# A change to a kernel

A Trainium2 kernel in Tile for eight cores. Each change is traced through the code before it is run; then its result is given, and at the end why.

## The inputs

From the reference program:

~~~python
D_MODEL = 1024
BATCH = 1
SEQ = 2048
DEPTH = 1
GRID_W = 64
CTX_LEN = 256
N_MIXERS = 2
N_A_LAYERS = (DEPTH + N_MIXERS - 1) // N_MIXERS
N_B_LAYERS = DEPTH // N_MIXERS
EPS = 1e-6
HG_EXPAND = 128
HG_HEADS = D_MODEL // HG_EXPAND
HG_DK = HG_EXPAND
HG_DV = D_MODEL // HG_HEADS
HG_F = HG_HEADS * HG_DK
CHUNK = 64
D_RNN = D_MODEL
LRU_BLOCKS = 4
LRU_BW = D_RNN // LRU_BLOCKS
LRU_CONV_W = 4
LRU_C = 8.0
D_FF = 2816
FFN_CONV_W = 3
kernel_name = "hybrid_hgrn2_rglru_convffn_prefix_dit"
_drawn_inputs = setup_float32
def setup_float32(seed: int = 0) -> dict:
    key = jax.random.key(0)
    ks = iter(jax.random.split(key, 32))
    nrm = lambda shape, s: jax.random.normal(next(ks), shape, jnp.float32) * s
    D = D_MODEL
    a0 = jax.random.uniform(next(ks), (N_B_LAYERS, 2, D_RNN), jnp.float32, 0.9, 0.999)
    sig = a0 ** (1.0 / LRU_C)
    lam = jnp.log(sig) - jnp.log1p(-sig)
    return {
        "x": nrm((BATCH, SEQ, D), 1.0),
        "c": nrm((BATCH, D), 1.0),
        "ctx": nrm((BATCH, CTX_LEN, D), 1.0),
        "c_ctx": nrm((D,), 1.0),
        "w_ada": nrm((DEPTH, D, 6 * D), D ** -0.5),
        "b_ada": nrm((DEPTH, 6 * D), 0.02),
        "norm_g": 1.0 + nrm((DEPTH, 2, D), 0.02),
        "hg_w_in": nrm((N_A_LAYERS, D, 5 * D), D ** -0.5),
        "hg_lb_logits": nrm((N_A_LAYERS + 1, 2, HG_F), 0.1),
        "hg_gnorm": 1.0 + nrm((N_A_LAYERS, HG_DV), 0.02),
        "hg_w_out": nrm((N_A_LAYERS, D, D), D ** -0.5),
        "lru_w_in": nrm((N_B_LAYERS, D, 2 * D_RNN), D ** -0.5),
        "lru_conv_w": nrm((N_B_LAYERS, LRU_CONV_W, D_RNN), LRU_CONV_W ** -0.5),
        "lru_conv_b": nrm((N_B_LAYERS, D_RNN), 0.02),
        "lru_wa": nrm((N_B_LAYERS, 2, LRU_BLOCKS, LRU_BW, LRU_BW), LRU_BW ** -0.5),
        "lru_ba": nrm((N_B_LAYERS, 2, D_RNN), 0.02),
        "lru_wx": nrm((N_B_LAYERS, 2, LRU_BLOCKS, LRU_BW, LRU_BW), LRU_BW ** -0.5),
        "lru_bx": nrm((N_B_LAYERS, 2, D_RNN), 0.02),
        "lru_lambda": lam,
        "lru_w_out": nrm((N_B_LAYERS, D_RNN, D), D_RNN ** -0.5),
        "ffn_w_up": nrm((DEPTH, D, 2 * D_FF), D ** -0.5),
        "ffn_conv_w": nrm((DEPTH, FFN_CONV_W, 2 * D_FF), FFN_CONV_W ** -0.5),
        "ffn_conv_b": nrm((DEPTH, 2 * D_FF), 0.02),
        "ffn_w_down": nrm((DEPTH, D_FF, D), D_FF ** -0.5),
        "final_g": 1.0 + nrm((D,), 0.02),
    }
def setup_float32(seed=0):
    import zlib
    import numpy as np
    out = dict(_drawn_inputs(seed))
    spreads = {}
    factors = {'ctx': 8.0,
     'c_ctx': 6.804,
     'norm_g': 3.368,
     'hg_lb_logits': 8.0,
     'hg_gnorm': 4.748,
     'ffn_conv_b': 5.261,
     'final_g': 2.82}
    for name, (base, spread) in spreads.items():
        noise = np.random.default_rng([zlib.crc32(name.encode()), seed]).standard_normal(out[name].shape)
        drawn = base * np.exp(spread * noise) if base else spread * noise
        out[name] = __import__('jax').numpy.asarray(drawn.astype(out[name].dtype))
    for name, factor in factors.items():
        out[name] = (out[name] * factor).astype(out[name].dtype)
    return out
def setup_inputs():
    return {k: jnp.asarray(v).astype(jnp.bfloat16) for k, v in setup_float32(0).items()}
~~~

## The kernel

This version passes the check below. Parts that the changes do not touch are left out, as marked.

~~~python
import numpy as np
from contextlib import ExitStack
from concourse import mybir
import concourse.bass as bass
from concourse.libnrt import PhysicalAddress, get_dma_mask_from_physical
from concourse.replica_groups import logical_to_physical_core_id
from concourse.masks import make_identity
AF = mybir.ActivationFunctionType
ALU = mybir.AluOpType
F32 = mybir.dt.float32
BF = mybir.dt.bfloat16
U16 = mybir.dt.uint16
D = 1024
KT = 8
NB = 4
C = 64
FF = 2816
NF = 22
EPS = 1e-6
GROUPS = [list(range(8))]
O_WOUT = 0
O_Q0 = 16384
O_OSRC = 40960
O_XT = 49280
O_HB = 53440
O_HC = 78016
O_WIN = 90304
O_Q1 = 53440
O_Q2 = 78016
O_ST = 100544
O_Q3 = 100544
O_WDN = 121024
O_TMP = 159424
O_WADA = 188448
O_H2 = 166080
O_AV = 170240
O_LAT = 181504
O_CT = 189696
FG = [(0, 6), (6, 6), (12, 5), (17, 5)]
BO = (0, -1, 1, 2, 3)
LNEXP = "natural_log_exp_and_others"
def input_shard_spec():
    return {}
def kernel(tc, ins, outs):
    nc = tc.nc
    pe, act, dve, pool, sp = nc.tensor, nc.scalar, nc.vector, nc.gpsimd, nc.sync
    out = outs[0]
    es = ExitStack()
    with es:
        def spool(name, bufs=1, **kw):
            return es.enter_context(tc.sbuf_pool(name=name, bufs=bufs, **kw))
        pid = sp.partition_id()
        cst = spool("cst")
        mp = spool("main")
        class Reg:
            def __init__(self, base):
                self.o = base
            def tile(self, shape, dt, name):
                n = 1
                for q in shape[1:]:
                    n *= q
                n *= 2 if dt in (BF, U16) else 4
                n = (n + 31) // 32 * 32
                t = mp.tile(shape, dt, name=name, offset=self.o, bufs=1, tag=name)
                self.o += n
                return t
        class Rot:
            def __init__(self, base, specs, bufs=2):
                self.m, self.nb = {}, {}
                for nm, nb, *bf in specs:
                    self.m[nm] = (base, nb)
                    self.nb[nm] = bf[0] if bf else bufs
                    base += nb * self.nb[nm]
                self.end = base
            def tile(self, shape, dt, name, tag=None):
                o, nb = self.m[tag or name]
                return mp.tile(shape, dt, name=name, offset=o, bufs=self.nb[tag or name],
                               tag="rot_" + (tag or name))
        ident = cst.tile([128, 128], BF, name="ident")
        make_identity(nc, ident[:])
        ones = cst.tile([128, 128], BF, name="ones")
        pool.memset(ones[:], 1.0)
        epst = cst.tile([128, 1], F32, name="epst")
        pool.memset(epst[:], EPS)
        half = cst.tile([128, 1], F32, name="half")
        pool.memset(half[:], -0.5)
        DDPOOL = True
        apid = act.partition_id()
        ep = Reg(O_TMP)
        epw = Reg(O_WADA)
        eq = Reg(O_Q0)
        wr = Reg(O_WIN)
        xt = ep.tile([128, 2, D], BF, name="xt")
        xv = ins["x"][0].rearrange("(j r t) d -> j r t d", j=NB, r=8)
        for j in range(NB):
            sp.dma_start(out=xt[(j % 2) * 64:(j % 2) * 64 + 64, j // 2, :],
                         in_=xv[j, bass.ds(pid, 1), :, :].rearrange("o t d -> (o t) d"))
        vc = cst.tile([16, 128], BF, name="vc")
        act.dma_start(out=vc[0:8, :], in_=ins["c"].rearrange("o (k p) -> (o k) p", p=128))
        act.dma_start(out=vc[8:16, :], in_=ins["c_ctx"].rearrange("(k p) -> k p", p=128))
        wada = epw.tile([128, KT, 256], BF, name="wada")
        wadb = epw.tile([128, KT, 512], BF, name="wadb")
        wada_v = ins["w_ada"][0].rearrange("(k p) n -> p k n", p=128)
        act.dma_start(out=wada[:], in_=wada_v[:, :, bass.ds(apid * 256, 256)])
        ct = ep.tile([32, D], BF, name="ct")
        sp.dma_start(out=ct[:], in_=ins["ctx"][0].rearrange("(r t) d -> r t d", r=8)[bass.ds(pid, 1), :, :]
                     .rearrange("o t d -> (o t) d"))
        win = wr.tile([128, KT, 5, 128], BF, name="win")
        win_v = ins["hg_w_in"][0].rearrange("(k p) (s h n) -> s p k h n", p=128, s=5, h=8)
        def load_win(s):
            return sp.dma_start(out=win[:, :, s, :],
                                in_=win_v[s][:, :, bass.ds(pid, 1), :].rearrange("p k o n -> p k (o n)"))
        load_win(1)
        load_win(2)
        v1 = cst.tile([80, 128], BF, name="v1")
# ... lines 116 to 120 left out
        sp.dma_start(out=v1[64:68, :], in_=lbv[bass.ds(pid, 1), :, :].rearrange("o a p -> (o a) p"))
        ps_es = ExitStack()
        pp = ps_es.enter_context(tc.psum_pool(name="pp", bufs=1))
        def after(dmas, inst):
            for d_ in dmas:
                tc.add_manual_dep(d_.ins, inst.ins.name,
                                  mybir.DependencyInfo(mybir.DependencyClass.Sync, mybir.DependencyReason.DATA),
                                  reason="order of the loads")
        act.preload_act_table_set(LNEXP)
        cps = pp.tile([128, 16], BF, name="cps", tag="tp", bufs=1)
        pe.transpose(cps[:], vc[:], ident[0:16, 0:16])
        cf = cst.tile([128, 16], F32, name="cf")
        dve.tensor_copy(out=cf[:], in_=cps[:])
        ce = cst.tile([128, 16], F32, name="ce")
# ... lines 135 to 137 left out
        csil = cst.tile([128, 16], BF, name="csil")
        dve.tensor_tensor(out=csil[:], in0=cf[:], in1=ce[:], op=ALU.mult)
        cs_v = csil[:].rearrange("p (s k) -> p k s", s=2)
        sq = ep.tile([128, D], BF, name="sq")
        sq2 = ep.tile([128, D], BF, name="sq2")
        ss = cst.tile([128, 3], F32, name="ss")
        rs = cst.tile([128, 3], F32, name="rs")
        xs = ep.tile([128, 2, D], BF, name="xs")
        cs = ep.tile([32, D], BF, name="cs")
        hs = ep.tile([128, NB, KT, C], BF, name="hs")
        hcs = ep.tile([128, KT, 32], BF, name="hcs")
        def norm_col(i, n):
            act.activation(out=rs[0:n, i:i + 1], in_=ss[0:n, i:i + 1], func=AF.Ln, scale=1.0 / D, bias=epst[0:n, :])
            act.activation(out=rs[0:n, i:i + 1], in_=rs[0:n, i:i + 1], func=AF.Exp, scale=-0.5)
        for i in range(2):
# ... lines 153 to 159 left out
            t = pp.tile([128, KT, 128], BF, name=f"xps{i}", tag="xp", bufs=1)
# ... lines 161 to 168 left out
        cxps = pp.tile([128, KT, 32], BF, name="cxps", tag="xp", bufs=1)
# ... lines 170 to 172 left out
        vps = pp.tile([128, 80], BF, name="vps", tag="tp", bufs=1)
        pe.transpose(vps[:, 0:69], v1[0:69, :], ident[0:69, 0:69])
        vec = cst.tile([128, 80], F32, name="vec")
        dve.tensor_copy(out=vec[:, 0:69], in_=vps[:, 0:69])
        gainv = vec[:, 68:69]
        msend = cst.tile([128, 6, 2], F32, name="msend")
        mrec1 = cst.tile([128, 8, 2, 2], F32, name="mrec1")
        mrec2 = cst.tile([128, 8, 4, 2], F32, name="mrec2")
        mps = pp.tile([128, 6, 2], F32, name="mps", tag="pj", bufs=4)
# ... lines 182 to 191 left out
        hb = [hp.tile([128, KT, 8, C], BF, name=f"hb{j}") for j in range(3)]
        hc = hp.tile([128, KT, 8, 32], BF, name="hc")
        hb.append(hp.tile([128, KT, 8, C], BF, name="hb3"))
# ... lines 195 to 202 left out
        shb = cst.tile([128, 2, KT], BF, name="shb")
        a1 = cst.tile([128, 2, KT], F32, name="a1")
# ... lines 205 to 209 left out
        after([load_win(s) for s in (0, 4)], a1i)
        after([sp.dma_start(out=wadb[:], in_=wada_v[:, :, bass.ds(pid * 512 + 2048, 512)])], a1i)
        xl = eq.tile([128, 2, D], BF, name="xl")
        sp.dma_start(out=xl[:], in_=ins["x"][0].rearrange("(r i p) d -> r p i d", r=8, p=128)[bass.ds(pid, 1)]
                     .rearrange("o p i d -> p (o i) d"))
        xh = eq.tile([2, D], BF, name="xh")
        sp.dma_start(out=xh[0:1, :], in_=ins["x"][0][bass.ds((pid * 256 + 2047) % 2048, 1), :])
        sp.dma_start(out=xh[1:2, :], in_=ins["x"][0][bass.ds((pid * 256 + 256) % 2048, 1), :])
        hmt = np.ones((8, 128, 2), np.float32)
        hmt[0, :, 0] = 0.0
        hmt[7, :, 1] = 0.0
        hmd = nc.inline_tensor(hmt, name="halo_mask")
        hm = cst.tile([128, 2], F32, name="hm")
        after([sp.dma_start(out=hm[:], in_=hmd[bass.ds(pid, 1), :, :].rearrange("o p t -> p (o t)"))], a1i)
        cw = cst.tile([88, 2, 128], BF, name="cw")
        cwv = ins["ffn_conv_w"][0].rearrange("t (m p) -> t m p", p=128)
        after([sp.dma_start(out=cw[0:44, 0, :], in_=cwv[0])], a1i)
        after([sp.dma_start(out=cw[44:88, 0, :], in_=cwv[1])], a1i)
        after([sp.dma_start(out=cw[0:44, 1, :], in_=cwv[2])], a1i)
        after([sp.dma_start(out=cw[44:88, 1, :], in_=ins["ffn_conv_b"][0].rearrange("(m p) -> m p", p=128))], a1i)
        fgb = cst.tile([128, D], BF, name="fgb")
        after([sp.dma_start(out=fgb[:], in_=ins["final_g"][:].partition_broadcast(128))], a1i)
        wout = Reg(O_WOUT).tile([128, KT, D], BF, name="wout")
        wout_v = ins["hg_w_out"][0].rearrange("(k p) n -> p k n", p=128)
        wup_v = ins["ffn_w_up"][0].rearrange("(k p) (s n) -> p s k n", p=128, s=2)
        wupq = [Reg(o).tile([128, 2, KT, n * 128], BF, name=f"wup{i}") for i, (o, (f0, n)) in
                enumerate(zip((O_Q0, O_Q1, O_Q2, O_Q3), FG))]
        wdn = Reg(O_WDN).tile([128, NF, D], BF, name="wdn")
        wdn_v = ins["ffn_w_down"][0].rearrange("(k p) n -> p k n", p=128)
        def load_up(i):
            f0, n = FG[i]
            r = []
            for s_ in range(2):
                for k in range(0, KT, 4):
                    r.append(sp.dma_start(out=wupq[i][:, s_, k:k + 4, :], in_=wup_v[:, s_, k:k + 4, f0 * 128:(f0 + n) * 128]))
            return r
        lm = cst.tile([128, 8], F32, name="lm")
# ... lines 247 to 251 left out
        lb = cst.tile([128, 2], F32, name="lb")
        omlb = cst.tile([128, 2], F32, name="omlb")
        nomlb = cst.tile([128, 2], F32, name="nomlb")
# ... lines 255 to 259 left out
        scm = Reg(O_OSRC + 6144).tile([128, 512], BF, name="scm")
        pool.memset(scm[:], 1.0)
        pool.memset(scm[:].rearrange("p (c t) -> p c t", t=C)[:, :, 0:1], 0.0)
        msk = []
        for d in range(2):
            mt = cst.tile([128, 4, 128], BF, name=f"msk{d}")
            pool.memset(mt[:], 1.0)
            for hf in range(2):
                blk = mt[hf * 64:hf * 64 + 64, :, :]
                own = blk[:, :, hf * 64:hf * 64 + 64]
                oth = blk[:, :, (1 - hf) * 64:(1 - hf) * 64 + 64]
                pool.memset(oth, 0.0)
                if d == 0:
                    pool.affine_select(out=own, in_=own, pattern=[[0, 4], [1, 64]], compare_op=ALU.is_ge,
                                       fill=0.0, base=0, channel_multiplier=-1)
                else:
                    pool.affine_select(out=own, in_=own, pattern=[[0, 4], [-1, 64]], compare_op=ALU.is_ge,
                                       fill=0.0, base=0, channel_multiplier=1)
            msk.append(mt)
# ... lines 279 to 284 left out
        E0 = cst.tile([128, 2, 36], F32, name="E0")
        E1T = cst.tile([128, 2, 36], F32, name="E1T")
        GAM = cst.tile([128, 2, 36], F32, name="GAM")
        vt = [st.tile([128, 2, 128], BF, name="vc_t")] + [st.tile([128, 4, 128], BF, name=f"vt{j}") for j in range(NB)]
        E1 = [[None] * NB for _ in range(2)]
        sbf = st.tile([128, 2, 32, 128], BF, name="sbf")
        sT = [[st.tile([128, 4, 128], BF, name=f"sT{d}{i}") for i in range(2)] for d in range(2)]
        kel = [kelr.tile([128, 512], BF, name=f"kel{d}") for d in range(2)]
        for d in range(2):
            pool.memset(kel[d][:], 0.0)
            for i in range(2):
                pool.memset(sT[d][i][:], 0.0)
        osr = Reg(O_OSRC)
        g1 = cst.tile([128, KT], F32, name="g1")
        sh2 = cst.tile([128, KT], F32, name="sh2")
        a2 = cst.tile([128, KT], F32, name="a2")
        g2 = cst.tile([128, KT], F32, name="g2")
        cwt = cst.tile([128, 4, 44], F32, name="cwt")
        xT = Reg(O_XT).tile([128, KT, 258], BF, name="xT")
        g2d = Reg(O_WADA + 4096).tile([128, KT, 128], BF, name="g2d")
        g2b = cst.tile([128, D], BF, name="g2b")
        LT = {}
        def qg_mm():
            bps2 = LT["b"] = pp.tile([128, 8], F32, name="bps2", tag="xp", bufs=1)
            for s, col in ((0, 0), (4, 4)):
                for k in range(KT):
                    pe.matmul(bps2[:, col:col + 1], lhsT=win[:, k, s, :], rhs=shb[:, 0, k:k + 1],
                              start=(k == 0), stop=(k == KT - 1))
        def qg_scale():
            for s, col in ((0, 0), (4, 4)):
                dve.tensor_copy(out=biv[:, col:col + 1], in_=LT["b"][:, col:col + 1])
                for k in range(KT):
                    dve.tensor_scalar(out=win[:, k, s, :], in0=win[:, k, s, :], scalar1=a1[:, 0, k:k + 1], scalar2=None,
                                      op0=ALU.mult)
        def mods_late():
            mps2 = LT["m"] = pp.tile([128, 6, 2], F32, name="mps2", tag="xp", bufs=1)
            for m in range(2, 6):
                for k in range(KT):
                    pe.matmul(mps2[:, m, :], lhsT=wadb[:, k, (m - 2) * 128:(m - 1) * 128], rhs=cs_v[:, k, :],
                              start=(k == 0), stop=(k == KT - 1))
        def mods_send():
            dve.tensor_copy(out=msend[:, 2:6, :], in_=LT["m"][:, 2:6, :])
            with tc.collective(replica_groups=GROUPS, shared_outs=[mrec2[:]], sems=1, stream="m") as cc:
                inc = cc.remote_dma_broadcast_einops(mrec2[:], msend[:, 2:6, :], remote_sem=cc.sems[0],
                                                     repeat="R P M F -> S P R M F")
                cc.wait_inc(cc.sems[0], inc, acquire=[mrec2[:]])
        def g2_vec():
            m2 = mrec2[:].rearrange("p r m s -> p (r m) s")
            dve.tensor_tensor(out=g1[:], in0=m2[:, 0:8, 0], in1=vec[:, 32:40], op=ALU.add)
            dve.tensor_tensor(out=sh2[:], in0=m2[:, 8:16, 0], in1=vec[:, 40:48], op=ALU.add)
            dve.tensor_tensor(out=a2[:], in0=m2[:, 16:24, 0], in1=vec[:, 48:56], op=ALU.add)
            dve.scalar_tensor_tensor(out=a2[:], in0=a2[:], scalar=1.0, in1=vec[:, 8:16], op0=ALU.add, op1=ALU.mult)
            dve.tensor_tensor(out=g2[:], in0=m2[:, 24:32, 0], in1=vec[:, 56:64], op=ALU.add)
            for k in range(KT):
                dve.tensor_scalar(out=g2d[:, k, :], in0=ident[:], scalar1=g2[:, k:k + 1], scalar2=None, op0=ALU.mult)
        def g2_mm(hh):
            t = LT["g", hh] = pp.tile([128, 512], F32, name="g2p", tag="xp", bufs=1)
            pe.matmul(t[:], lhsT=ones[:], rhs=g2d[:, 4 * hh:4 * hh + 4, :], start=True, stop=True)
        def g2_cp(hh):
            dve.tensor_copy(out=g2b[:, hh * 512:hh * 512 + 512], in_=LT["g", hh][:])
        def x_t(i):
            t = LT["x", i] = pp.tile([128, KT, 128], BF, name="xtp", tag="xp", bufs=1)
            for k in range(KT):
                pe.transpose(t[:, k, :], xl[:, i, k * 128:(k + 1) * 128], ident[:])
        def x_tc(i):
            dve.tensor_copy(out=xT[:, :, 1 + 128 * i:129 + 128 * i], in_=LT["x", i][:])
        def x_halo():
            t = LT["h"] = pp.tile([128, KT, 2], BF, name="xtp2", tag="tp", bufs=1)
            for k in range(KT):
                pe.transpose(t[:, k, :], xh[:, k * 128:(k + 1) * 128], ident[0:2, 0:2])
        def x_halo_c():
            dve.tensor_copy(out=xT[:, :, 0:258:257], in_=LT["h"][:])
        def conv_vec(i):
            t = LT["c", i] = pp.tile([128, 88], BF, name="cwp", tag="tp", bufs=1)
            pe.transpose(t[:], cw[:, i, :], ident[0:88, 0:88])
        def conv_vec_c(i):
            dve.tensor_copy(out=cwt[:, 2 * i:2 * i + 2, :].rearrange("p a m -> p (a m)"), in_=LT["c", i][:])
        ms = es.enter_context(ExitStack())
        ms.enter_context(tc.manual_schedule(engines={mybir.EngineType.Activation, mybir.EngineType.PE,
                                                     mybir.EngineType.DVE, mybir.EngineType.Pool}))
        bps = pp.tile([128, 8], F32, name="bps", tag="pj", bufs=4)
        biv = cst.tile([128, 8], F32, name="biv")
        def bias_col(s, which, col):
            for k in range(KT):
                pe.matmul(bps[:, col:col + 1], lhsT=win[:, k, s, :], rhs=shb[:, which, k:k + 1],
                          start=(k == 0), stop=(k == KT - 1))
        wc = Reg(O_OSRC).tile([128, KT, 3, 128], BF, name="wc")
# ... lines 372 to 380 left out
        vbp = pp.tile([1, 2, 128], F32, name="vbp", tag="tp", bufs=1)
        vbr = cst.tile([1, 2, 128], BF, name="vbr")
# ... lines 383 to 386 left out
        for k in range(KT):
            pool.tensor_scalar(out=wc[:, k, 2, :], in0=win[:, k, 3, :], scalar1=a1[:, 1, k:k + 1], scalar2=0.0,
                               op0=ALU.mult, op1=ALU.add)
            dve.tensor_scalar(out=win[:, k, 3, :], in0=win[:, k, 3, :], scalar1=a1[:, 0, k:k + 1], scalar2=None,
                              op0=ALU.mult)
        after([sp.dma_start(out=wout[:, k:k + 4, :], in_=wout_v[:, k:k + 4, :]) for k in (0, 4)], a1i)
# ... lines 393 to 395 left out
        GRP = ((0, -1), (1, 2), (3,))
        NPH = 2 * len(GRP) + 2
        grp_of = {b: i for i, g_ in enumerate(GRP) for b in g_}
        res = {"pj": 4, "tp": 1, "u": 1, "xp": 1, "sg": 6, "kk": 4, "bb": 3, "e2": 2, "kec": 2, "q_": 2, "S0": 5, "S1": 5,
               "ktf": 3}
        class Op:
            def __init__(self, eng, cost, fn, deps=(), acq=None, rel=(), ph=None, ready=0.0, bias=0.0):
                self.eng, self.cost, self.fn, self.deps = eng, cost, fn, [d_ for d_ in deps if d_ is not None]
                self.acq, self.rel, self.ph, self.ready, self.bias = acq, list(rel), ph, ready, bias
                self.readers = 0
                for o in self.rel:
                    o.readers += 1
                self.end = None
                ops.append(self)
        BOL = [(b, d) for b in BO for d in range(2)]
        ARR = {0: 26.0, -1: 27.6, 1: 30.6, 2: 33.6, 3: 36.5}
        T = {}
        M, SGO, KKO, LNO, SCO, DDO, E0O, E2O, EEO, KEO, TPO, KTO = ({} for _ in range(12))
        VO, VCO, UO, GMO = {}, {}, {}, {}
        SB_O = {}
        def w_of(b, d):
            return (lambda k: wc[:, k, d, :]) if b < 0 else (lambda k: win[:, k, 1 + d, :])
        def dims(b):
            n = 256 if b < 0 else 512
            return n, n // C
        def mm512(key, name, w, h, n=512):
            ps = pp.tile([128, 512], F32, name=name, tag="pj", bufs=4)
            for k in range(KT):
                pe.matmul(ps[:, 0:n], lhsT=w(k), rhs=h[:, k, :, :], start=(k == 0), stop=(k == KT - 1))
            T[key] = ps
        def f_m(b, d):
            mm512(("z", b, d), "zps", w_of(b, d), hc if b < 0 else hb[b], dims(b)[0])
        def f_s(b, d):
            n = dims(b)[0]
            sg = T["sg", b, d] = tmp.tile([128, 512], F32, name="sg")
            bc = (5 if b < 0 else 1) + d
            act.activation(out=sg[:, 0:n], in_=T["z", b, d][:, 0:n], func=AF.Sigmoid, bias=biv[:, bc:bc + 1])
        def f_kk(b, d):
            n = dims(b)[0]
            kk = T["kk", b, d] = kkr.tile([128, 512], BF, name="kk")
            pool.tensor_scalar(out=kk[:, 0:n], in0=T["sg", b, d][:, 0:n], scalar1=nomlb[:, d:d + 1],
                               scalar2=omlb[:, d:d + 1], op0=ALU.mult, op1=ALU.add)
        def f_ln(b, d):
            n = dims(b)[0]
            sg = T["sg", b, d]
            act.activation(out=sg[:, 0:n], in_=sg[:, 0:n], func=AF.Ln, scale=omlb[:, d:d + 1], bias=lb[:, d:d + 1])
        def f_scan(b, d):
            n = dims(b)[0]
            lf = T["sg", b, d]
            bb = T["bb", b, d] = tmp.tile([128, 512], F32, name="bb")
            r = slice(None, None, 1 if d == 0 else -1)
            dve.tensor_tensor_scan(out=bb[:, 0:n][:, r], data0=scm[:, 0:n], data1=lf[:, 0:n][:, r], initial=0.0,
                                   op0=ALU.mult, op1=ALU.add)
        def views(b, d):
            n, nch = dims(b)
            ref, last = (C // 2, C - 1) if d == 0 else (C - 1 - C // 2, 0)
            return (T["bb", b, d][:, 0:n].rearrange("p (c t) -> p c t", t=C),
                    T["sg", b, d][:, 0:n].rearrange("p (c t) -> p c t", t=C), ref, last, nch)
        def f_dd(b, d):
            b3, d3, ref, last, nch = views(b, d)
            pool.tensor_tensor(out=d3, in0=b3, in1=b3[:, :, ref:ref + 1].to_broadcast([128, nch, C]), op=ALU.subtract)
        def f_e0(b, d):
            b3, d3, ref, last, nch = views(b, d)
            act.activation(out=E0[:, d, pos(b, d):pos(b, d) + nch], in_=b3[:, :, ref], func=AF.Exp)
        def f_e2(b, d):
            b3, d3, ref, last, nch = views(b, d)
            n = dims(b)[0]
            e2 = T["e2", b, d] = tmp.tile([128, 512], BF, name="e2")
            act.activation(out=e2[:, 0:n], in_=T["sg", b, d][:, 0:n], func=AF.Exp, scale=-1.0)
            act.activation(out=E1T[:, d, pos(b, d):pos(b, d) + nch], in_=d3[:, :, last], func=AF.Exp)
        def f_ee(b, d):
            ee = E1[d][b] = st.tile([128, 512], BF, name=f"qe_{d}_{b}")
            act.activation(out=ee[:], in_=T["sg", b, d][:], func=AF.Exp)
        def f_ke(b, d):
            n = dims(b)[0]
            ke = st.tile([128, 512], BF, name=f"ke_{d}_{b}") if b >= 0 else tmp.tile([128, 256], BF, name="kec")
            dve.tensor_tensor(out=ke[:, 0:n], in0=T["kk", b, d][:, 0:n], in1=T["e2", b, d][:, 0:n], op=ALU.mult)
            T["ke", b, d] = ke
        def f_tp(b, d):
            tp = T["tp", b, d] = pp.tile([128, 4, 128], BF, name="tp", tag="tp", bufs=1)
            for i in range(dims(b)[0] // 128):
                pe.transpose(tp[:, i, :], T["ke", b, d][:, i * 128:(i + 1) * 128], ident[:])
        def f_kt(b, d, eng):
            n4 = dims(b)[0] // 128
            if d == 0:
                kt = mp.tile([128, 4, 128], BF, name=f"kt_{d}_{b}", tag="ktf", bufs=3, offset=ktf)
            else:
                kt = st.tile([128, n4, 128], BF, name=f"kt_{d}_{b}")
            (dve.tensor_copy if eng == "DVE" else act.copy)(out=kt[:, 0:n4, :], in_=T["tp", b, d][:, 0:n4, :])
            T["kt", b, d] = kt
        def f_v(b):
            h = hc if b < 0 else hb[b]
            ps = pp.tile([128, 4, 128], F32, name="vps2", tag="pj", bufs=4)
            g = 4 if b < 0 else 2
            for i in range(dims(b)[0] // 128):
                pe.matmul(ps[:, i, :], lhsT=ones[0:1, :], rhs=vbr[0:1, 1 if b < 0 else 0, :], start=True, stop=False)
                for k in range(KT):
                    w = wc[:, k, 2, :] if b < 0 else win[:, k, 3, :]
                    pe.matmul(ps[:, i, :], lhsT=h[:, k, i * g:(i + 1) * g, :].rearrange("p r t -> p (r t)"), rhs=w,
                              start=False, stop=(k == KT - 1))
            T["v", b] = ps
        def f_vc(b):
            n4 = dims(b)[0] // 128
            act.copy(out=vt[b + 1][:, 0:n4, :], in_=T["v", b][:, 0:n4, :])
        def f_u(b, d):
            ue = pp.tile([128, 4, 128], F32, name="ue", tag="ue")
            uo = pp.tile([128, 4, 128], F32, name="uo", tag="uo")
            kt, v_ = T["kt", b, d], vt[b + 1]
            for i in range(dims(b)[1] // 2):
                pe.matmul(ue[:, i, :], lhsT=kt[0:64, i, :], rhs=v_[0:64, i, :], start=True, stop=True)
                pe.matmul(uo[:, i, :], lhsT=kt[64:128, i, :], rhs=v_[64:128, i, :], start=True, stop=True)
            T["u", b, d] = (ue, uo)
        def f_gam(b, d):
            lo, hi = pos(b, d), pos(b, d) + dims(b)[1]
            step = -1 if d == 0 else 1
            if b < 0:
                lo, hi = (lo + 1, hi) if d == 0 else (lo, hi - 1)
            dve.tensor_tensor(out=GAM[:, d, lo:hi], in0=E0[:, d, lo:hi], in1=E1T[:, d, lo + step:hi + step], op=ALU.mult)
        def f_sbf(b, d, c, eng, prev):
            p = pos(b, d) + c
            step = -1 if d == 0 else 1
            o, i = sbf[:, d, b * 8 + c, :], T["S", prev][:]
            if eng == "Pool":
                pool.tensor_scalar(out=o, in0=i, scalar1=E1T[:, d, p + step:p + step + 1], scalar2=E0[:, d, p:p + 1],
                                   op0=ALU.mult, op1=ALU.mult)
            elif eng == "ACT":
                act.mul(out=o, in_=i, mul=GAM[:, d, p:p + 1])
            else:
                dve.tensor_scalar(out=o, in0=i, scalar1=GAM[:, d, p:p + 1], scalar2=None, op0=ALU.mult)
        def f_st(b, d, c, prev, key):
            u = T["u", b, d][c % 2][:, c // 2, :]
            s2 = T["S", key] = mp.tile([128, 128], F32, name="S", tag=f"S{d}", bufs=5, offset=O_ST + 2560 * d)
            if prev is None:
                dve.tensor_copy(out=s2[:], in_=u)
            else:
                p = pos(b, d) + c
                dve.scalar_tensor_tensor(out=s2[:], in0=T["S", prev][:], scalar=GAM[:, d, p:p + 1], in1=u,
                                         op0=ALU.mult, op1=ALU.add)
        def f_q(b):
            mm512(("q", b), "qps", lambda k: win[:, k, 0, :], hb[b])
        def f_qs(b):
            sg = T["qs", b] = tmp.tile([128, 512], BF, name="sgq", tag="sg")
            act.activation(out=sg[:], in_=T["q", b][:], func=AF.Sigmoid, bias=biv[:, 0:1])
        def f_qq(b):
            q_ = T["q_", b] = tmp.tile([128, 512], BF, name="q_")
            dve.scalar_tensor_tensor(out=q_[:], in0=T["q", b][:], scalar=biv[:, 0:1], in1=T["qs", b][:], op0=ALU.add,
                                     op1=ALU.mult)
        def f_qe(b, d):
            dve.tensor_tensor(out=E1[d][b][:], in0=E1[d][b][:], in1=T["q_", b][:], op=ALU.mult)
        def f_g(b):
            mm512(("g", b), "gps", lambda k: win[:, k, 4, :], hb[b])
        def f_gs(b):
            sg = T["gs", b] = tmp.tile([128, 512], BF, name="sgg", tag="sg")
            act.activation(out=sg[:], in_=T["g", b][:], func=AF.Sigmoid, bias=biv[:, 4:5])
        def f_gg(b):
            g_ = T["gg", b] = st.tile([128, 512], BF, name=f"g_{b}")
            dve.scalar_tensor_tensor(out=g_[:], in0=T["g", b][:], scalar=biv[:, 4:5], in1=T["gs", b][:], op0=ALU.add,
                                     op1=ALU.mult)
        c3 = lambda t_: t_[:].rearrange("p (c t) -> p c t", t=C)
        def f_kel(b, d):
            ea = 0 if d == 0 else 32
            pool.tensor_copy(out=c3(kel[d])[:, :, ea:ea + 32], in_=c3(T["ke", b, d])[:, :, ea:ea + 32])
        def f_sc(b, d):
            sc = T["sc", b, d] = pp.tile([128, 4, 128], F32, name="sc", tag="pj", bufs=4)
            ea, la = (0, 32) if d == 0 else (32, 0)
            ke = T["ke", b, d]
            for i in range(4):
                o3 = sc[:, i, :].rearrange("p (c t) -> p c t", t=C)
                q3 = c3(E1[d][b])[:, 2 * i:2 * i + 2, :]
                pe.matmul(o3[:, :, ea:ea + 32], lhsT=kel[d][:, i * 128:(i + 1) * 128], rhs=q3[:, :, ea:ea + 32],
                          start=True, stop=True)
                pe.matmul(o3[:, :, la:la + 32], lhsT=ke[:, i * 128:(i + 1) * 128], rhs=q3[:, :, la:la + 32],
                          start=True, stop=True)
        def f_mk(b, d, it):
            dve.copy_predicated(out=sT[d][it % 2][:], mask=msk[d][:].bitcast(U16), data=T["sc", b, d][:])
        def f_o(b, it):
            op = T["o", b] = pp.tile([128, 512], F32, name="op", tag="pj", bufs=4)
            for i in range(4):
                sl = op[:, i * 128:(i + 1) * 128]
                pe.matmul(sl, lhsT=vt[b + 1][:, i, :], rhs=sT[0][it % 2][:, i, :], start=True, stop=False)
                pe.matmul(sl, lhsT=vt[b + 1][:, i, :], rhs=sT[1][it % 2][:, i, :], start=False, stop=False)
                for c in (2 * i, 2 * i + 1):
                    for d in range(2):
                        pe.matmul(op[:, c * C:(c + 1) * C], lhsT=sbf[:, d, b * 8 + c, :],
                                  rhs=E1[d][b][:, c * C:(c + 1) * C], start=False, stop=(c % 2 == 1 and d == 1))
        def f_sq(b):
            sq_ = T["osq", b] = tmp.tile([128, 512], BF, name="osq", tag="q_")
            act.activation(out=sq_[:], in_=T["o", b][:], func=AF.Square)
        def f_ms(b):
            m_ = T["ms", b] = pp.tile([128, 512], F32, name="ms", tag="xp", bufs=1)
            pe.matmul(m_[:], lhsT=ones[:], rhs=T["osq", b][:], start=True, stop=True)
        def f_rl(b):
            rr = T["rr", b] = tmp.tile([128, 512], F32, name="orr", tag="bb")
            act.activation(out=rr[:], in_=T["ms", b][:], func=AF.Ln, scale=1.0 / 128, bias=epst[:])
        def f_re(b):
            rb = T["rb", b] = tmp.tile([128, 512], BF, name="orb", tag="e2")
            act.activation(out=rb[:], in_=T["rr", b][:], func=AF.Exp, scale=-0.5)
        def f_gr(b):
            gr = T["gr", b] = kkr.tile([128, 512], BF, name="ogr", tag="kk")
            dve.tensor_tensor(out=gr[:], in0=T["gg", b][:], in1=T["rb", b][:], op=ALU.mult)
        def f_os(b):
            if "osrc" not in T:
                osrc = T["osrc"] = osr.tile([128, 8, 258], BF, name="osrc")
                pool.memset(osrc[:, 0, 0:1], 0.0)
                pool.memset(osrc[:, 7, 257:258], 0.0)
            osrc = T["osrc"]
            dve.scalar_tensor_tensor(out=osrc[:, 2 * b:2 * b + 2, 1:257], in0=T["o", b][:].rearrange("p (s t) -> p s t", s=2),
                                     scalar=gainv, in1=T["gr", b][:].rearrange("p (s t) -> p s t", s=2), op0=ALU.mult,
                                     op1=ALU.mult)
        from functools import partial as P_
        for b, d in BOL:
            hf = 0.5 if b < 0 else 1.0
            gi_ = grp_of[b]
            i = (b, d)
            m = M[i] = Op("PE", 2.0 * hf, P_(f_m, b, d), [M[b_, d_] for b_, d_ in BOL if grp_of[b_] < gi_], acq="pj",
                          ready=ARR[b])
            s = SGO[i] = Op("ACT", .1 + .47 * hf, P_(f_s, b, d), [m], acq="sg", rel=[m], ph=2 * gi_)
# ... lines 613 to 622 left out
            ke = KEO[i] = Op("DVE", .08 + .26 * hf, P_(f_ke, b, d), [e2, kk], rel=[kk, e2], acq="kec" if b < 0 else None)
            tp_ = TPO[i] = Op("PE", .27 * hf, P_(f_tp, b, d), [ke], acq="tp", rel=[ke] if b < 0 else [])
            KTO[i] = Op(("ACT", "DVE"), (.5 * hf, .05 + .28 * hf), P_(f_kt, b, d), [tp_], rel=[tp_], acq="ktf" if d == 0 else None)
            if d == 1:
                v = VO[b] = Op("PE", 3.3 * hf, P_(f_v, b), acq="pj", ready=ARR[b])
                VCO[b] = Op("ACT", .48 * hf, P_(f_vc, b), [v], rel=[v])
        qw = Op("PE", .5, qg_mm, [VO[1]], acq="xp")
        qws = [Op("DVE", 2.6, qg_scale, [qw], rel=[qw])]
        def chain(b, d, prev, slot):
            i = (b, d)
            u = UO[i] = Op("PE", .4 if b >= 0 else .2, P_(f_u, b, d), [KTO[i], VCO[b], slot], acq="u",
                           rel=[KTO[i]] if d == 0 else [])
            pb = None if b < 0 else ((b - 1 if b > 0 else -1) if d == 0 else (b + 1 if b < 3 else -1))
# ... lines 636 to 648 left out
        SBF_O = {(b, d): [] for b in range(NB) for d in range(2)}
# ... lines 650 to 654 left out
        QO, QE, GO, GG = {}, {}, {}, {}
        allm = list(M.values())
        for b in (3, 2, 1, 0):
            q = QO[b] = Op("PE", 2.0, P_(f_q, b), allm + qws + list(VCO.values()), acq="pj")
            qs = Op("ACT", .57, P_(f_qs, b), [q], acq="sg", ph=NPH - 2)
            qq = Op("DVE", .66, P_(f_qq, b), [qs], acq="q_", rel=[q, qs])
            for d in range(2):
                QE[b, d] = Op("DVE", .34, P_(f_qe, b, d), [qq, EEO[b, d]], rel=[qq])
        for b in (3, 2, 1, 0):
            g = GO[b] = Op("PE", 2.0, P_(f_g, b), allm + qws + list(VCO.values()), acq="pj")
            gs = Op("ACT", .57, P_(f_gs, b), [g], acq="sg", ph=NPH - 2)
            GG[b] = Op("DVE", .66, P_(f_gg, b), [gs], rel=[g, gs])
        SCR, MK, OO, FIN = {}, {}, {}, {}
        allg = list(GO.values()) + list(QO.values())
        for it, b in enumerate((3, 2, 1, 0)):
            for d in range(2):
                kl = Op("Pool", .34, P_(f_kel, b, d), [KEO[b, d], SCR.get((b + 1, d))])
                sc = SCR[b, d] = Op("PE", .5, P_(f_sc, b, d), [kl, QE[b, d], OO.get(b + 2)], acq="pj")
                MK[b, d] = Op("DVE", .6, P_(f_mk, b, d, it), [sc, OO.get(b + 2)], rel=[sc])
            o = OO[b] = Op("PE", 1.7, P_(f_o, b, it), [MK[b, 0], MK[b, 1], VCO[b]] + SBF_O[b, 0] + SBF_O[b, 1] + allg
                           + list(QE.values()), acq="pj")
            sq_ = Op("ACT", .48, P_(f_sq, b), [o], acq="q_", ph=NPH - 1)
            ms_ = Op("PE", .27, P_(f_ms, b), [sq_], acq="xp", rel=[sq_])
            rl = Op("ACT", .57, P_(f_rl, b), [ms_], acq="bb", rel=[ms_], ph=NPH - 1)
            re = Op("ACT", .52, P_(f_re, b), [rl], acq="e2", rel=[rl], ph=NPH - 1)
            gr = Op("DVE", .34, P_(f_gr, b), [re, GG[b]], acq="kk", rel=[re])
            FIN[b] = Op("DVE", .66, P_(f_os, b), [gr], rel=[gr, o])
        mo = Op("PE", .8, mods_late, acq="xp", bias=100, ready=48.0)
        mod = Op("DVE", .1, mods_send, [mo], rel=[mo], bias=100)
        mod = Op("CC", 7.0, lambda: None, [mod])
        xo = None
        for i in range(2):
            xo = Op("PE", .9, P_(x_t, i), [mo, xo], acq="xp", ready=47.0, bias=-200)
            xo = Op("DVE", .6, P_(x_tc, i), [xo], rel=[xo], bias=-200)
        xo = Op("PE", .3, x_halo, [mo, xo], acq="tp", ready=47.0, bias=-200)
        xo = Op("DVE", .1, x_halo_c, [xo], rel=[xo], bias=-200)
        for i in range(2):
            xo = Op("PE", .1, P_(conv_vec, i), [mo, xo], acq="tp", ready=47.0, bias=-200)
            xo = Op("DVE", .2, P_(conv_vec_c, i), [xo], rel=[xo], bias=-200)
        go = Op("DVE", 1.7, g2_vec, [mod], bias=-300)
        for i in range(2):
            gp = Op("PE", .25, P_(g2_mm, i), [go], acq="xp", bias=-300)
            go = Op("DVE", .6, P_(g2_cp, i), [gp], rel=[gp], bias=-300)
        succ = {o: [] for o in ops}
        for o in ops:
            o.deps = list(dict.fromkeys(o.deps))
            for d_ in o.deps:
                succ[d_].append(o)
        cmin = lambda o: min(o.cost) if isinstance(o.cost, tuple) else o.cost
        for o in reversed(ops):
            o.pri = 0.0
        def rank(o, memo={}):
            if id(o) not in memo:
                memo[id(o)] = cmin(o) + .12 + max([rank(x) for x in succ[o]], default=0.0)
            return memo[id(o)]
        for o in ops:
            o.pri = rank(o) + o.bias
        now, phase = 25.0, 0
        free = {"PE": 25.0, "ACT": 25.0, "DVE": 25.0, "Pool": 25.0, "CC": 0.0}
        todo = list(ops)
        releases = []
        nph = [sum(1 for o in ops if o.ph == i) for i in range(NPH)]
        LAT = .12
        while todo:
            for r in [r for r in releases if r[0] <= now + 1e-9]:
                res[r[1]] += 1
                releases.remove(r)
            did = False
            cand = [o for o in todo if o.ready <= now + 1e-9 and all(d_.end is not None and d_.end + LAT <= now + 1e-9
                                                                     for d_ in o.deps)]
            cand.sort(key=lambda o: -o.pri)
            for o in cand:
                engs = o.eng if isinstance(o.eng, tuple) else (o.eng,)
                costs = o.cost if isinstance(o.cost, tuple) else (o.cost,)
                for e_, c_ in zip(engs, costs):
                    if free[e_] > now + 1e-9 or (o.acq and res[o.acq] == 0):
                        continue
                    if o.ph is not None and o.ph != phase:
                        continue
                    if len(engs) > 1:
                        o.fn(eng=e_)
                    else:
                        o.fn()
                    if o.acq:
                        res[o.acq] -= 1
                    o.end = free[e_] = now + c_
                    for r in o.rel:
                        r.readers -= 1
                        r.lastend = max(getattr(r, "lastend", 0.0), o.end)
                        if r.readers == 0 and r.acq:
                            releases.append((r.lastend + LAT, r.acq))
                    todo.remove(o)
                    did = True
                    if o.ph is not None:
                        nph[o.ph] -= 1
                        if nph[o.ph] == 0 and phase < NPH - 1:
                            phase += 1
                            if phase % 2 == 1:
                                act.preload_act_table_set(LNEXP)
                            free["ACT"] += 1.3
                    break
            if not did:
                nxt = [f for f in free.values() if f > now + 1e-9] + [r[0] for r in releases if r[0] > now + 1e-9]
                nxt += [o.ready for o in todo if o.ready > now + 1e-9]
                nxt += [o.end + LAT for o in ops if o.end is not None and o.end + LAT > now + 1e-9]
                assert nxt, (res, phase, [(o.eng, o.fn.func.__name__, o.fn.args) for o in todo[:30] if hasattr(o.fn, 'func')])
                now = min(nxt)
        ms.close()
        osrc = T["osrc"]
        dve.tensor_copy(out=osrc[:, 0:7, 257], in_=osrc[:, 1:8, 1])
        dve.tensor_copy(out=osrc[:, 1:8, 0], in_=osrc[:, 0:7, 256])
        oT = osr.tile([128, 8, 258], BF, name="oT")
        with tc.collective(replica_groups=GROUPS, shared_outs=[oT[:]], sems=1) as cc:
            inc = cc.remote_dma_broadcast_einops(oT[:], osrc[:], remote_sem=cc.sems[0], rearrange="R P S F -> S P R F")
            a2a = cc.last_trigger
            cc.wait_inc(cc.sems[0], inc, acquire=[oT[:]])
        load_up(1)
        for i in (2, 3):
            after(load_up(i), a2a)
        wdl = []
        for k in range(0, NF, 4):
            n_ = min(4, NF - k)
            wdl.append(sp.dma_start(out=wdn[:, k:k + n_, :], in_=wdn_v[:, k:k + n_, :]))
        after(wdl, a2a)
        ps_es.close()
        ps_es2 = ExitStack()
        pq = ps_es2.enter_context(tc.psum_pool(name="pq", bufs=1))
        avr = Reg(O_AV)
        ctr = Reg(O_CT)
        latT = avr.tile([128, KT, 258], F32, name="latT")
        sqt = ctr.tile([128, KT, 258], BF, name="sqt")
        r2 = ctr.tile([128, 258], F32, name="r2")
        h2 = Reg(O_H2).tile([128, KT, 258], BF, name="h2")
        identf = cst.tile([128, 128], F32, name="identf")
        dve.tensor_copy(out=identf[:], in_=ident[:])
        lat = Reg(O_LAT).tile([128, 2, D], F32, name="lat")
        av = Reg(O_AV + 8256).tile([128, NF, 256], BF, name="av")
        ft = Rot(O_CT, [("t10", 1024), ("t11", 1024), ("t20", 1024), ("t21", 1024), ("t30", 512), ("t31", 512), ("sl", 512)])
        allr = Reg(O_Q0).tile([128, 2, 2, 8, 512], BF, name="allr")
        UP = {}
        def warm(n_):
            t = pq.tile([128, 512], F32, name="warm", tag="mi")
            for _ in range(n_):
                pe.matmul(t[:], lhsT=ones[:], rhs=wout[:, 0, 0:512], start=True, stop=True)
        def up_new(f, s):
            UP[f, s] = pq.tile([128, 258], F32, name="up", tag="up", bufs=5)
        def up_mm(f, s, k):
            gi = max(i for i in range(4) if FG[i][0] <= f)
            fl = f - FG[gi][0]
            pe.matmul(UP[f, s][:], lhsT=wupq[gi][:, s, k, fl * 128:(fl + 1) * 128], rhs=h2[:, k, :],
                      start=(k == 0), stop=(k == KT - 1))
        def conv(f):
            uu = []
            for s in range(2):
                m = s * NF + f
                up = UP[f, s]
                t1 = ft.tile([128, 256], F32, name="t1", tag=f"t1{s}")
                act.activation(out=t1[:], in_=up[:, 1:257], func=AF.Identity, scale=cwt[:, 1, m:m + 1], bias=cwt[:, 3, m:m + 1])
                t2 = ft.tile([128, 256], F32, name="t2", tag=f"t2{s}")
                dve.scalar_tensor_tensor(out=t2[:], in0=up[:, 0:256], scalar=cwt[:, 0, m:m + 1], in1=t1[:], op0=ALU.mult, op1=ALU.add)
                t3 = ft.tile([128, 256], BF, name="t3", tag=f"t3{s}")
                dve.scalar_tensor_tensor(out=t3[:], in0=up[:, 2:258], scalar=cwt[:, 2, m:m + 1], in1=t2[:], op0=ALU.mult, op1=ALU.add)
                uu.append(t3)
            sl = ft.tile([128, 256], BF, name="sl")
            act.activation(out=sl[:], in_=uu[0][:], func=AF.Silu)
            pool.tensor_tensor(out=av[:, f, :], in0=sl[:], in1=uu[1][:], op=ALU.mult)
        with tc.manual_schedule(engines={mybir.EngineType.PE, mybir.EngineType.Activation, mybir.EngineType.DVE}):
            warm(12)
            msp = pq.tile([128, 258], F32, name="msp", tag="mi")
            def ms_mm(m):
                pe.matmul(msp[:], lhsT=ones[:], rhs=sqt[:, m, :], start=(m == 0), stop=(m == KT - 1))
            for m in range(KT):
                yp = pq.tile([128, 258], F32, name="yp", tag="up", bufs=5)
                for k in range(8):
                    pe.matmul(yp[:], lhsT=wout[:, k, m * 128:(m + 1) * 128], rhs=oT[:, k, :], start=(k == 0), stop=(k == 7))
                dve.scalar_tensor_tensor(out=latT[:, m, :], in0=yp[:], scalar=g1[:, m:m + 1], in1=xT[:, m, :],
                                         op0=ALU.mult, op1=ALU.add)
                act.activation(out=sqt[:, m, :], in_=latT[:, m, :], func=AF.Square)
                if m >= 2:
                    ms_mm(m - 2)
            ms_mm(KT - 2)
            ms_mm(KT - 1)
            act.activation(out=r2[:], in_=msp[:], func=AF.Ln, scale=1.0 / D, bias=epst[:])
            act.activation(out=r2[:], in_=r2[:], func=AF.Exp, scale=-0.5)
            warm(8)
            for f in range(2):
                for s in range(2):
                    up_new(f, s)
            for m in range(KT):
                hx = mp.tile([128, 258], F32, name="hx", offset=O_CT + 6144, bufs=2)
                dve.scalar_tensor_tensor(out=hx[:], in0=latT[:, m, :], scalar=a2[:, m:m + 1], in1=r2[:],
                                         op0=ALU.mult, op1=ALU.mult)
                act.activation(out=h2[:, m, :], in_=hx[:], func=AF.Identity, bias=sh2[:, m:m + 1])
                dve.tensor_tensor(out=h2[:, m, 0:258:257], in0=h2[:, m, 0:258:257], in1=hm[:], op=ALU.mult)
                for f in range(2):
                    for s in range(2):
                        up_mm(f, s, m)
            conv(0)
            conv(1)
        def lat_tr(i, hh):
            t = pq.tile([128, 4, 128], F32, name="ltp", tag="mi")
            for k in range(4):
                pe.transpose(t[:, k, :], latT[:, hh * 4 + k, 1 + i * 128:129 + i * 128], identf[:])
            act.activation(out=lat[:, i, hh * 512:hh * 512 + 512], in_=t[:].rearrange("p k n -> p (k n)"), func=AF.Copy)
        for f in range(2, NF):
            for s in range(2):
                up_new(f, s)
                for k in range(KT):
                    up_mm(f, s, k)
            conv(f)
            if 7 <= f < 15:
                for i in range(2):
                    pool.memset(allr[:, i, (f - 7) // 4, (f - 7) % 4 * 2:(f - 7) % 4 * 2 + 2, :].bitcast(F32), 0.0)
            if 16 <= f < 20:
                lat_tr((f - 16) // 2, f % 2)
        l2r = Reg(O_WOUT)
        def to_rank0(i, hh, res):
            dst = allr[:, i, :, :] if hh is None else allr[:, i, hh, :, :]
            with tc.collective(replica_groups=GROUPS, shared_outs=[dst], sems=1, stream=f"o{i}{hh}") as cc:
                for arm in tc.SwitchCoreId([mybir.EngineType.Pool]):
                    r = arm.logical % 8
                    phys = [logical_to_physical_core_id(arm.logical - r + x, arm.node_id_4) for x in range(8)]
                    masks = [get_dma_mask_from_physical(p_, phys[0]) for p_ in phys]
                    home = PhysicalAddress.from_phys(phys[0])
                    cc.remote_dma(dst[:, r, :], res, remote_sem=cc.sems[0], pid=home.pnc, routing_id=home.rid,
                                  dma_engine_mask=masks[r])
                    if r == 0:
                        cc.wait_inc(cc.sems[0], sum(bin(m_).count("1") for m_ in masks), acquire=[dst])
        for i in range(2):
            l2 = l2r.tile([128, D], F32, name=f"l2_{i}")
            junk = l2r.tile([128, D], BF, name=f"junk{i}")
            fs = cst.tile([128, 4], F32, name=f"fs{i}")
            cols = ((0, 512), (512, 1024)) if i == 0 else ((0, 512), (512, 768), (768, 1024))
            for n_, (c0, c1) in enumerate(cols):
                dp = pq.tile([128, 512], F32, name="dp", tag="dp", bufs=2)
                for f in range(NF):
                    pe.matmul(dp[:, 0:c1 - c0], lhsT=av[:, f, i * 128:(i + 1) * 128], rhs=wdn[:, f, c0:c1],
                              start=(f == 0), stop=(f == NF - 1))
                dve.tensor_tensor(out=l2[:, c0:c1], in0=dp[:, 0:c1 - c0], in1=g2b[:, c0:c1], op=ALU.mult)
                dve.tensor_tensor(out=l2[:, c0:c1], in0=l2[:, c0:c1], in1=lat[:, i, c0:c1], op=ALU.add)
                act.activation(out=junk[:, c0:c1], in_=l2[:, c0:c1], func=AF.Square, accum_out=fs[:, n_:n_ + 1])
            for n_ in range(1, len(cols)):
                pool.tensor_tensor(out=fs[:, 0:1], in0=fs[:, 0:1], in1=fs[:, n_:n_ + 1], op=ALU.add)
            pool.tensor_scalar(out=fs[:, 0:1], in0=fs[:, 0:1], scalar1=1.0 / D, scalar2=EPS, op0=ALU.mult, op1=ALU.add)
            pool.tensor_tensor(out=fs[:, 0:1], in0=fs[:, 0:1], in1=half[:], op=ALU.pow)
            for hh in range(2):
                res = l2r.tile([128, 512], BF, name=f"res{i}{hh}")
                hs_ = slice(hh * 512, hh * 512 + 512)
                dve.scalar_tensor_tensor(out=res[:], in0=l2[:, hs_], scalar=fs[:, 0:1], in1=fgb[:, hs_], op0=ALU.mult, op1=ALU.mult)
                to_rank0(i, hh, res[:])
                sp.dma_start(out=out[0].rearrange("(r i p) d -> i p r d", r=8, p=128)[i][:, :, hs_], in_=allr[:, i, hh])
        ps_es2.close()
~~~

## The check

Each version is built for the chip and then run in the instruction-level simulator with its race detector on. The run must end, and the outputs must be finite and agree with the reference within bounds. A version can fail by a data race, a semaphore race, a deadlock, NaN or inf, wrong values, a read of memory that it has not written, or a refusal by the build. The simulator fills memory that was never written with NaN and refuses most reads of bytes that still belong to an earlier tile. Tile gives a tile its slot at its first write; tiles of one tag take their slots in the order in which the code first writes them, while other ready work may be reordered; a deadlock over slots is found when the kernel is built.

## Change 1, to the kernel above

~~~diff
--- before.py
+++ after.py
@@ -34,8 +34,8 @@
 O_WADA = 188448
 O_H2 = 166080
 O_AV = 170240
-O_LAT = 181504
-O_CT = 189696
+O_LAT = 40960
+O_CT = 189760
 FG = [(0, 6), (6, 6), (12, 5), (17, 5)]
 BO = (0, -1, 1, 2, 3)
 LNEXP = "natural_log_exp_and_others"
@@ -759,6 +759,9 @@
                 nxt += [o.end + LAT for o in ops if o.end is not None and o.end + LAT > now + 1e-9]
                 assert nxt, (res, phase, [(o.eng, o.fn.func.__name__, o.fn.args) for o in todo[:30] if hasattr(o.fn, 'func')])
                 now = min(nxt)
+        wt = pp.tile([128, 512], F32, name="warm0", tag="xp", bufs=1)
+        for _ in range(12):
+            pe.matmul(wt[:], lhsT=ones[:], rhs=sbf[:, 0, 0:4, :], start=True, stop=True)
         ms.close()
         osrc = T["osrc"]
         dve.tensor_copy(out=osrc[:, 0:7, 257], in_=osrc[:, 1:8, 1])
@@ -793,7 +796,7 @@
         allr = Reg(O_Q0).tile([128, 2, 2, 8, 512], BF, name="allr")
         UP = {}
         def warm(n_):
-            t = pq.tile([128, 512], F32, name="warm", tag="mi")
+            t = pq.tile([128, 512], F32, name="warm", tag="dp", bufs=2)
             for _ in range(n_):
                 pe.matmul(t[:], lhsT=ones[:], rhs=wout[:, 0, 0:512], start=True, stop=True)
         def up_new(f, s):
@@ -819,7 +822,6 @@
             act.activation(out=sl[:], in_=uu[0][:], func=AF.Silu)
             pool.tensor_tensor(out=av[:, f, :], in0=sl[:], in1=uu[1][:], op=ALU.mult)
         with tc.manual_schedule(engines={mybir.EngineType.PE, mybir.EngineType.Activation, mybir.EngineType.DVE}):
-            warm(12)
             msp = pq.tile([128, 258], F32, name="msp", tag="mi")
             def ms_mm(m):
                 pe.matmul(msp[:], lhsT=ones[:], rhs=sqt[:, m, :], start=(m == 0), stop=(m == KT - 1))
@@ -845,7 +847,7 @@
                 dve.scalar_tensor_tensor(out=hx[:], in0=latT[:, m, :], scalar=a2[:, m:m + 1], in1=r2[:],
                                          op0=ALU.mult, op1=ALU.mult)
                 act.activation(out=h2[:, m, :], in_=hx[:], func=AF.Identity, bias=sh2[:, m:m + 1])
-                dve.tensor_tensor(out=h2[:, m, 0:258:257], in0=h2[:, m, 0:258:257], in1=hm[:], op=ALU.mult)
+                pool.tensor_tensor(out=h2[:, m, 0:258:257], in0=h2[:, m, 0:258:257], in1=hm[:], op=ALU.mult)
                 for f in range(2):
                     for s in range(2):
                         up_mm(f, s, m)
@@ -856,6 +858,8 @@
             for k in range(4):
                 pe.transpose(t[:, k, :], latT[:, hh * 4 + k, 1 + i * 128:129 + i * 128], identf[:])
             act.activation(out=lat[:, i, hh * 512:hh * 512 + 512], in_=t[:].rearrange("p k n -> p (k n)"), func=AF.Copy)
+        ms2 = es.enter_context(ExitStack())
+        ms2.enter_context(tc.manual_schedule(engines={mybir.EngineType.PE}))
         for f in range(2, NF):
             for s in range(2):
                 up_new(f, s)
@@ -865,8 +869,9 @@
             if 7 <= f < 15:
                 for i in range(2):
                     pool.memset(allr[:, i, (f - 7) // 4, (f - 7) % 4 * 2:(f - 7) % 4 * 2 + 2, :].bitcast(F32), 0.0)
-            if 16 <= f < 20:
-                lat_tr((f - 16) // 2, f % 2)
+            if 5 <= f < 9:
+                lat_tr((f - 5) // 2, (f - 5) % 2)
+        ms2.close()
         l2r = Reg(O_WOUT)
         def to_rank0(i, hh, res):
             dst = allr[:, i, :, :] if hh is None else allr[:, i, hh, :, :]
~~~

### Trace

1. Hunks, in order.
 - `O_LAT` 181504 → 40960 moves `lat`; `O_CT` 189696 → 189760 moves `sqt`, `r2`, `ft` and `hx`.
 - New tile `warm0` (pp, tag `xp`) with 12 matmuls reading `sbf[:, 0, 0:4, :]`.
 - `warm` moves from tag `mi` to tag `dp`, bufs 2.
 - `warm(12)` is removed.
 - The halo multiply on `h2` goes from DVE to Pool.
 - `ms2` opens a PE-only manual schedule over the loop `f = 2..21`.
 - `lat_tr` runs at f = 5..8 instead of 16..19; `ms2.close()` follows the loop.

2. `O_CT`. `av` starts at 170240 + 8256 = 178496 and takes 22·512 = 11264 bytes, so it ends at 189760, exactly the new base. Before, the first `t10` slot shared 64 bytes with `av`; now it does not. `sqt` fills 189760..193888 and `r2` ends at 194920. `hx` starts at 195904, and two slots of about 1 KiB stay below 198100. The `ft` sum is 8·1024 + 6·512 = 11264, ending at 201024.

3. Does the extra 64 bytes fit? The printed `cst` tiles, padded to 32 bytes:
 - `ident`, `ones`, `vc`, `v1` 1024; `epst`, `half`, `csil`, `ss`, `rs` 160; `cf`, `ce` 128; `vec` 320; `msend` 64; `mrec1`, `mrec2` 384.
 - `shb`, `a1`, `hm` 128; `cw` 512; `fgb`, `g2b` 4096; `lm` and the three lower-bound tiles 128; the masks 2048.
 - `E0`, `E1T`, `GAM` 864; four vectors 128; `cwt` 704; `biv` 32; `vbr` 512; `identf` 512; `fs0`, `fs1` 64.
 The sum is 11808. 201024 + 11808 = 212832 against 208 KiB = 212992, the usable size that the Trainium skill's page "SBUF — State Buffer" gives approximately. It fits on the printed tiles; tiles on unprinted lines cannot be counted.

4. `warm0`. `f_o(0, ...)` reads `sbf[:, d, b * 8 + c, :]` for every c, so chunks 0..3 of d = 0 are written beforehand by the `f_sbf` operations (partly left out: chain). The output is 512 fp32 = 2 KiB, one bank; lhsT is 128×128 bf16. Earlier `xp` tiles (among them `ms`, `g2p`, `xtp`) have all had their readers issued when the `while todo` loop ends, so the slot comes free. Nobody reads the result, so no uninitialised value spreads.

5. `warm` on tag `dp`. The banks of `pq` are `up` 5, `mi` 1, `dp` 2: eight in all. `warm(8)` takes one `dp` slot, has no reader, and is released after its eighth matmul, long before the first `dp` product. The removed `warm(12)` carried no data and no wait that another line uses. This closes.

6. Halo multiply on Pool. `h2` and `hm` are both in SBUF, so Pool may read and write them; no PSUM operand appears. ACT writes `h2[:, m, :]`, Pool rewrites columns 0 and 257, and PE reads all 258. These are three accesses of one tile, so the tracked dependencies produce the semaphores. Pool lies outside the manual schedule, and nothing ahead of it there needs a later PE step. This also closes.

7. `lat` at its new place. It holds 2·1024·4 = 8192 bytes: 40960..49152. Old tenants are `osrc` (40960..45088) and `oT` (45088..49216). `osrc` is last read by the all-to-all, and `oT` by the eight `yp` groups. Both precede f = 5, so their releases can be had.

8. Who else lives there? `allr = Reg(O_Q0).tile([128, 2, 2, 8, 512], BF)` takes 2·2·8·512·2 = 32768 bytes from 16384: 16384..49152. Its last quarter, i = 1, hh = 1, starts at 16384 + 24576 = 40960. So `lat` and `allr[:, 1, 1]` are the same 8192 bytes. In the former layout `lat` was at 181504 and did not meet `allr`.

9. Lifetimes. `lat` is read by `in1=lat[:, i, c0:c1]` up to i = 1, columns 768..1024. `allr` is first written by the memsets in the `f = 7..14` trips, then by the `remote_dma` transfers, and last read by the output DMAs. Both tiles are needed, and the slot of one waits for the release of the other. Which one takes the bytes first?

10. Suppose `lat` first. `allr` then waits until the i = 1 add. No `lat` reader needs `allr`: `l2` needs `dp`, `g2b` and `lat`. The Pool memsets can be passed by the `av` multiplies, since Pool is not under manual order. `l2_*`, `junk*` and `res*` have separate places in 0..16384. Every send would be late, but the program would end.

11. Suppose `allr` first. `lat`'s first write, the ACT copy in `lat_tr(0, 0)`, waits for `allr`'s release. That release needs the output DMAs, which need the sends, which need `res`, which needs `l2`, which needs `lat`. The cycle is closed. PE also stops: `ltp` has tag `mi` with one slot, the copy that frees it is stuck, and under `ms2` PE cannot pass the second `lat_tr` at f = 6. Then f = 7 and later never issue.

12. Which order do the lines give? `allr`'s bytes also hold `wup0`: 2·8·768·2 = 24576, so 16384..40960, groups f = 0..5. `allr` can start once `up_mm(5, 1, 7)` is done; `oT` and `osrc` are free by then. At f = 5 PE runs those 16 matmuls and then, after `conv(5)`, the four `lat_tr(0, 0)` transposes; only after these is the ACT copy ready. The memset of the f = 7 trip reads nothing, and the bytes that it needs are free at the end of `up_mm(5, 1, 7)`. Pool is free then, because the f = 5 `av` multiply waits for ACT and DVE work in `conv(5)`.

13. Does code order protect `lat`? The tags differ, so the rule that orders first writes within one tag does not say which of the two comes first. If nothing else holds the memset back, it is ready four fp32 transposes earlier than the copy, on an engine with nothing better ready. That gives `allr` the bytes first and leads into step 11. If the slot allocator ranks the earlier-written ACT copy first regardless of readiness, step 10 applies instead.

14. Could this be a race or wrong values? The overlapping tiles are ordered by slot waits, so the damage is a wait without end.

15. Weighing. Space, PSUM slots, engine legality and first writes close. The fault met first is the circular wait between `lat` at 40960 and `allr` over 16384..49152, expected at the build's slot allocation. It depends on `allr` winning the slot, which step 12 makes the likelier order. The forecast is a deadlock.

Verdict before the run: it deadlocks (chance of passing: 33 in 100).

### Result

The version passed the check.

## Why change 1 passed

A near version deadlocked:

~~~text
concourse.bass_interp.DeadlockException: Deadlock detected!
Tile dp_3896 (needed by I-3897, InstMatmult from kernel.py::896) is waiting for a slot of tag 'dp' (without tag= or offset=, a tile's tag is its name) of pool 'pq' (bufs=2); all of that tag's slots are held by dp_2672, dp_2698.
Tile lat_1754 (needed by I-2105, InstActivation from kernel.py::860) is waiting for a slot of tag 'lat' (without tag= or offset=, a tile's tag is its name) of pool 'main' (bufs=1); live tiles on the bytes of that tag's free slots: av_1755.
Tile ltp_2139 (needed by I-2140, InstMatmult from kernel.py::859) is waiting for a slot of tag 'mi' of pool 'pq' (bufs=1); all of that tag's slots are held by ltp_2100.
[cut]
~~~

From that version to this one:

~~~diff
--- before.py
+++ after.py
@@ -35,6 +35,6 @@
 O_H2 = 166080
 O_AV = 170240
-O_LAT = 181504
-O_CT = 189696
+O_LAT = 40960
+O_CT = 189760
 FG = [(0, 6), (6, 6), (12, 5), (17, 5)]
 BO = (0, -1, 1, 2, 3)
~~~

`lat` needs bytes that can be had in the f = 5 trip, because the ACT copy that frees `ltp` is its first write. `ltp` has one slot of tag `mi`, and `ms2` keeps PE in program order.

`O_LAT = 40960` gives it 40960..49152. The last earlier tenants `osrc` and `oT` are done by then; `wc` and `scm` had to leave before those two could be written. `allr` (16384..49152) also covers those bytes, but its first memset stands in the f = 7 trip. Had `allr` come first, its release would need `res`, hence `l2`, hence `lat`: a cycle. The pass therefore implies that `lat` came first. `allr` then waits for the last `lat` read, and no `lat` reader needs it.

In the near version `O_LAT = 181504` puts `lat` at 181504..189696, inside `av` (178496..189760), which is live from `conv(0)`. The message says so: `lat_1754` waits on `av_1755`, and `ltp_2139` waits because `ltp_2100` holds `mi`. PE then cannot reach the remaining up-projections, so `av` never completes. The two held `dp` slots are likely unfinished sums over `av`. The `O_CT` line only takes the tiles placed there off the last 64 bytes of `av`; the printed part of the message names none of them.

The rule, from the message: a tile waits while live tiles hold its bytes. The build found the cycle, so no program reached a chip.

The trace in hindsight. Step 13 went wrong: "That gives `allr` the bytes first". It assumed that the memset is ready a few transposes sooner and wins the slot over a copy written two trips earlier. No printed rule says so, and step 13 itself named the alternative. Step 10 had already traced the order that the pass implies. Step 15 rests its forecast on the same assumption. Step 7 also leaves out two old tenants of these bytes, `wc` (40960..47104) and `scm` (47104..48128), which is harmless because `osrc` and `oT` come after them.

Step 8 says the former layout "did not meet `allr`", which is true, but no step compared 181504..189696 with the `av` range of step 2. That comparison shows what the move of `lat` was for. The passing kernel had this overlap too. There PE was outside manual order in that loop, and `in1=g2b[:, c0:c1]` frees each `dp` before the add that reads `lat`. So `av` could be fully read and released first.

Step 2 ends `r2` at 194920; `Reg` pads it to 194944, which is harmless.

To carry over. When a tile's first write moves earlier into an engine's manual order, list every tile on its bytes that is live at that point and test whether that tile's release needs later work of the same engine. Where two tiles await the same bytes, trace both orders and do not let a small difference in readiness decide.
